# A change to a kernel

A Trainium2 kernel in Tile. Each change is traced through the code before it is run; then its result is given, and at the end why.

## The inputs

From the reference program:

~~~python
D_MODEL = 1024
BATCH = 1
SEQ = 2048
DEPTH = 1
CHUNK = 64
Q_BLOCK = 128
EPS = 1e-6
SB_HEADS = 8
SB_HEAD_DIM = 64
SB_WIDTH = SB_HEADS * SB_HEAD_DIM
MLA_HEADS = 8
MLA_NOPE_DIM = 64
MLA_ROPE_DIM = 32
MLA_V_DIM = 64
MLA_Q_LORA = 384
MLA_KV_LORA = 256
MLA_QK_DIM = MLA_NOPE_DIM + MLA_ROPE_DIM
MLA_WIDTH = MLA_HEADS * MLA_V_DIM
ROPE_THETA = 10000.0
N_BRANCH = 2
IN_SPLIT_SIZES = (SB_WIDTH, SB_WIDTH, SB_WIDTH, SB_WIDTH,
                  MLA_Q_LORA, MLA_KV_LORA, MLA_ROPE_DIM, MLA_WIDTH,
                  N_BRANCH * D_MODEL)
IN_COLS = sum(IN_SPLIT_SIZES)
kernel_name = "hybrid_stickbreaking_mla_gated_block"
_drawn_inputs = setup_inputs
def setup_inputs(seed: int = 0) -> dict:
    key = jax.random.key(seed)
    ks = jax.random.split(key, 16)
    f32 = jnp.float32
    def nrm(k, shape, fan_in):
        return jax.random.normal(k, shape, f32) * (fan_in ** -0.5)
    def gain(k, n):
        return 1.0 + 0.01 * jax.random.normal(k, (DEPTH, n), f32)
    return {
        "x": jax.random.normal(ks[0], (BATCH, SEQ, D_MODEL), f32),
        "norm_in_g": gain(ks[1], D_MODEL),
        "w_in": nrm(ks[2], (DEPTH, D_MODEL, IN_COLS), D_MODEL),
        "b_gate": 0.1 * jax.random.normal(ks[3], (DEPTH, N_BRANCH * D_MODEL), f32),
        "q_norm_g": gain(ks[4], MLA_Q_LORA),
        "w_q_up": nrm(ks[5], (DEPTH, MLA_Q_LORA, MLA_HEADS * MLA_QK_DIM), MLA_Q_LORA),
        "kv_norm_g": gain(ks[6], MLA_KV_LORA),
        "w_kv_up": nrm(ks[7], (DEPTH, MLA_KV_LORA, MLA_HEADS * (MLA_NOPE_DIM + MLA_V_DIM)), MLA_KV_LORA),
        "w_o_sb": nrm(ks[8], (DEPTH, SB_WIDTH, D_MODEL), SB_WIDTH),
        "w_o_mla": nrm(ks[9], (DEPTH, MLA_WIDTH, D_MODEL), MLA_WIDTH),
        "w_out": nrm(ks[10], (DEPTH, D_MODEL, D_MODEL), D_MODEL),
        "norm_f_g": 1.0 + 0.01 * jax.random.normal(ks[11], (D_MODEL,), f32),
    }
def setup_inputs(seed=0):
    import zlib
    import numpy as np
    out = dict(_drawn_inputs(seed))
    spreads = {}
    factors = {'norm_in_g': 8.0, 'b_gate': 7.292, 'q_norm_g': 8.0, 'kv_norm_g': 8.0, 'norm_f_g': 5.653}
    for name, (base, spread) in spreads.items():
        noise = np.random.default_rng([zlib.crc32(name.encode()), seed]).standard_normal(out[name].shape)
        drawn = base * np.exp(spread * noise) if base else spread * noise
        out[name] = __import__('jax').numpy.asarray(drawn.astype(out[name].dtype))
    for name, factor in factors.items():
        out[name] = (out[name] * factor).astype(out[name].dtype)
    return out
~~~

## The kernel

This version passes the check below. Parts that the changes do not touch are left out, as marked.

~~~python
from contextlib import ExitStack
import numpy as np
import concourse.bass as bass
import concourse.tile as tile
from concourse import mybir
F32 = mybir.dt.float32
F16 = mybir.dt.float16
AF = mybir.ActivationFunctionType
ALU = mybir.AluOpType
AX = mybir.AxisListType
P = 128
S = 2048
D = 1024
NB = S // P
KD = D // P
H = 8
WB = 384
EPS = 1e-6
HS = 2.0 ** 10
WS = 2.0 ** 14
PS = 2.0 ** 14
QS = 2.0 ** -20
TINY = 1e-30
NEG = -3.0e38
PLAN = [17] * 8 + [10] * 7 + [2]
SCALES = ("g", 5)
TAIL = {5: "g0", 7: "g1", 9: "m0", 12: "m1"}
def block_kernel(tc, x, norm_in_g, w_in, w_ck, b_gate, q_norm_g, w_q_up, kv_norm_g, w_kv_up,
                 w_o_sb, w_o_mla, w_out, norm_f_g, rope, out):
    nc = tc.nc
    V, A, G, T, SP = nc.vector, nc.scalar, nc.gpsimd, nc.tensor, nc.sync
    with ExitStack() as ctx:
        const = ctx.enter_context(tc.tile_pool(name="const", bufs=1))
        big = ctx.enter_context(tc.tile_pool(name="big", bufs=1))
        wctx = ctx.enter_context(ExitStack())
        wst = wctx.enter_context(tc.tile_pool(name="wst", bufs=2, side="right"))
        sm = ctx.enter_context(tc.tile_pool(name="sm", bufs=6))
        dram = ctx.enter_context(tc.tile_pool(name="dram", bufs=1, space=bass.MemoryType.DRAM))
        qk_d = [dram.tile([P, NB, 6, 128], F16, name=f"qkd{b}") for b in range(H // 2)]
        v_d = [dram.tile([P, NB, 2, 128], F16, name=f"vd{b}") for b in range(H // 2)]
        mq_d = [dram.tile([P, NB, 4, 3, 128], F16, name=f"mqd{g}") for g in range(2)]
        mk_d = dram.tile([P, NB, H + 1, 128], F16, name="mkd")
        mv_d = dram.tile([P, NB, H, 128], F16, name="mvd")
        o_d = dram.tile([P, NB, 1024], F32, name="od")
        g_d = [dram.tile([P, 3072], F32, name=f"gd{i}") for i in range(NB)]
        g_in = const.tile([P, KD], F32, name="g_in")
        g_q = const.tile([P, 3], F32, name="g_q")
        g_kv = const.tile([P, 2], F32, name="g_kv")
        rp = const.tile([P, NB, 64], F32, name="rp")
        mhalf = const.tile([P, 1], F32, name="mhalf")
        SP.dma_start(out=g_in, in_=norm_in_g)
        SP.dma_start(out=g_q, in_=q_norm_g)
        SP.dma_start(out=g_kv, in_=kv_norm_g)
        SP.dma_start(out=rp, in_=rope)
        V.memset(mhalf, -0.5)
        def largest_square(g, n, name):
            a = const.tile([P, 1], F32, name=name)
            t = const.tile([P, n], F32, name=name + "t")
            V.tensor_tensor(out=t, in0=g, in1=g, op=ALU.mult)
            V.tensor_reduce(out=a, in_=t, axis=AX.X, op=ALU.max)
            return a
# ... lines 62 to 64 left out
        wjunk = const.tile([P, 1024], mybir.dt.bfloat16, name="wjunk")
        def inv_rms(ssq, c1, c0, f):
            V.tensor_scalar(out=f, in0=ssq, scalar1=c1, scalar2=c0, op0=ALU.mult, op1=ALU.add)
            G.tensor_tensor(out=f, in0=f, in1=mhalf, op=ALU.pow)
        def bound_of(ss, g2, m, rm):
            V.tensor_reduce(out=m, in_=ss, axis=AX.X, op=ALU.add)
            if g2 is not None:
                V.tensor_tensor(out=m, in0=m, in1=g2, op=ALU.mult)
            G.partition_all_reduce(m, m, P, bass.bass_isa.ReduceOp.max)
            V.tensor_scalar(out=m, in0=m, scalar1=TINY, scalar2=None, op0=ALU.max)
            G.tensor_tensor(out=rm, in0=m, in1=mhalf, op=ALU.pow)
            V.tensor_tensor(out=m, in0=m, in1=rm, op=ALU.mult)
        def prep_w(src, kk, n, g, g2, name):
            m = const.tile([P, 1], F32, name=f"m_{name}")
            am = sm.tile([P, KD], F32, name="am", tag="am")
            kh = 4 if kk == 8 else kk
            st = []
            for k0 in range(0, kk, kh):
                s = wst.tile([P, 4 * WB], F32, name="wf", tag="wf")[:, 0:kh * n].rearrange("p (k c) -> p k c", c=n)
                SP.dma_start(out=s, in_=src[:, k0:k0 + kh, :])
                for k in range(0, kh, 2):
                    A.activation(out=wjunk[:, 0:2 * n], in_=s[:, k:k + 2, :].rearrange("p k c -> p (k c)"), func=AF.Square,
                                 accum_out=am[:, (k0 + k) // 2:(k0 + k) // 2 + 1])
                st.append(s)
            gs = sm.tile([P, KD], F32, name="gs", tag="gs")
            rm = sm.tile([P, 1], F32, name="rm", tag="rm")
            bound_of(am[:, 0:kk // 2], g2, m, rm)
            V.tensor_scalar(out=gs[:, 0:kk], in0=g, scalar1=rm, scalar2=WS, op0=ALU.mult, op1=ALU.mult)
            hi = wst.tile([P, 8 * WB], F16, name="wh", tag="wh")[:, 0:kk * n].rearrange("p (k c) -> p k c", c=n)
            lo = wst.tile([P, 8 * WB], F16, name="wl", tag="wl")[:, 0:kk * n].rearrange("p (k c) -> p k c", c=n)
            for k in range(kk):
                s = st[k // kh][:, k % kh, :]
                A.activation(out=hi[:, k, :], in_=s, func=AF.Copy, scale=gs[:, k:k + 1])
                V.scalar_tensor_tensor(out=lo[:, k, :], in0=s, scalar=gs[:, k:k + 1], in1=hi[:, k, :],
                                       op0=ALU.mult, op1=ALU.subtract)
            return hi, lo, m
        def split(src, scale, hi, lo):
            A.activation(out=hi, in_=src, func=AF.Copy, scale=scale)
            V.scalar_tensor_tensor(out=lo, in0=src, scalar=scale, in1=hi, op0=ALU.mult, op1=ALU.subtract)
        def gemm(ps, xh, xl, wh, wl, kk, first=True, last=True):
            for k in range(kk):
                T.matmul(out=ps, lhsT=xh(k), rhs=wh(k), start=(k == 0), stop=False)
                T.matmul(out=ps, lhsT=xh(k), rhs=wl(k), start=False, stop=False)
                T.matmul(out=ps, lhsT=xl(k), rhs=wh(k), start=False, stop=(k == kk - 1))
        tps = []
        with ExitStack() as tctx:
            actx = tctx.enter_context(ExitStack())
            psum = actx.enter_context(tc.tile_pool(name="psum", bufs=2, space=bass.MemoryType.PSUM))
            un = actx.enter_context(tc.tile_pool(name="un", bufs=3))
            kvp = actx.enter_context(tc.tile_pool(name="kvp", bufs=3))
            one = actx.enter_context(tc.tile_pool(name="one", bufs=1))
            rctx = wctx.enter_context(ExitStack())
            rows = rctx.enter_context(tc.tile_pool(name="rows", bufs=2, side="right"))
            more = []
            count = [0]
            def ps_mm():
                return psum.tile([P, 512], F32, name="mm", tag="mm")
            def ps_z():
                return psum.tile([P, 1024], F32, name="z", tag="z")
            def ps_av():
                return psum.tile([P, 512], F32, name="av", tag="av")
            hT = [big.tile([P, 2 * KD, S // 2], F16, name=f"hT{a}", tag=f"big{a}") for a in range(2)]
            junk = one.tile([P, WB], mybir.dt.bfloat16, name="junk")
            def u_tile():
                return un.tile([P, 1032], F32, name="U", tag="U")
            def b_tile():
                return un.tile([P, 1032], F32, name="B", tag="B")
            def hl_tile(n):
                count[0] += 1
                pool, bufs = (more[0], 3) if more and count[0] % 5 % 2 == 0 else (un, 2)
                return pool.tile([P, 2048], F16, name="hl", tag="hl", bufs=bufs)[:, 0:2 * n]
            def hlT_tile():
                pool, bufs = (more[0], 3) if more and count[0] % 5 % 2 == 0 else (un, 2)
                return pool.tile([P, 16, 128], F16, name="hlT", tag="hlT", bufs=bufs)
            for i in range(NB):
                xt = (b_tile() if i % 2 else u_tile())[:, 0:1024]
                SP.dma_start(out=xt, in_=x[i * P:(i + 1) * P, :])
                hl = (hlT_tile().rearrange("p a c -> p (a c)") if i % 2 else hl_tile(1024))
                ssq = sm.tile([P, 1], F32, name="ssq", tag="ssq")
                f = sm.tile([P, 1], F32, name="f", tag="f")
                A.activation(out=hl[:, 0:1024], in_=xt, func=AF.Square, accum_out=ssq)
                inv_rms(ssq, HS ** -2 / D, EPS * HS ** -2, f)
                split(xt, f, hl[:, 0:1024], hl[:, 1024:2048])
                SP.dma_start_transpose(out=hT[i // 8][:, :, i % 8 * P:(i % 8 + 1) * P], in_=hl)
            def proj(ps, i, wh, wl):
                hi = hT[i // 8][:, :, i % 8 * P:(i % 8 + 1) * P]
                gemm(ps, lambda k: hi[:, k, :], lambda k: hi[:, KD + k, :],
                     lambda k: wh[:, k, :], lambda k: wl[:, k, :], KD)
            def sb_prep(hp):
                wh, wl, m = prep_w(w_in[hp], KD, WB, g_in, g2_in, f"sb{hp}")
                zc = const.tile([P, 1], F32, name=f"zc{hp}")
                nzc = const.tile([P, 1], F32, name=f"nzc{hp}")
                of = const.tile([P, 1], F32, name=f"of{hp}")
                V.tensor_scalar(out=zc, in0=m, scalar1=m, scalar2=2.0 ** -11, op0=ALU.mult, op1=ALU.mult)
                V.tensor_scalar(out=nzc, in0=zc, scalar1=-1.0, scalar2=None, op0=ALU.mult)
                V.tensor_scalar(out=of, in0=m, scalar1=2.0 ** -4 / PS, scalar2=None, op0=ALU.mult)
                return wh, wl, zc, nzc, of
            def sb_project(hp, pre):
                wh, wl = pre[0:2]
                for i in range(NB):
                    ps = ps_mm()[:, 0:WB]
                    proj(ps, i, wh, wl)
                    r = rows.tile([P, 1536], F16, name="r", tag="r", bufs=3)
# ... lines 168 to 171 left out
                    rt = rows.tile([P, 12, 128], F16, name="rt", tag="rt", bufs=3)
# ... lines 173 to 176 left out
            def av_chunk(av, hl, vt, blk0, n, first, last):
                nb = n // P
                t = hlT_tile()
                SP.dma_start_transpose(out=t[:, 0:2 * nb, :], in_=hl)
                for j in range(nb):
                    v = vt[blk0 // 8][:, blk0 % 8 + j, :]
                    T.matmul(out=av[:, 0:64], lhsT=t[:, j, :], rhs=v[:, 0:64],
                             start=(first and j == 0), stop=False)
                    T.matmul(out=av[:, 0:64], lhsT=t[:, j, :], rhs=v[:, 64:128], start=False, stop=False)
                    T.matmul(out=av[:, 0:64], lhsT=t[:, nb + j, :], rhs=v[:, 0:64],
                             start=False, stop=(last and j == nb - 1))
            def o_group(col):
                cur = {}
                def put(av, f, i):
                    if i % 4 == 0:
                        cur["t"] = kvp.tile([P, 4, 64], F32, name="ot", tag="ot", bufs=2)
                    o = cur["t"][:, i % 4, :]
                    A.activation(out=o, in_=av[:, 0:64], func=AF.Copy, scale=f)
                    if i % 4 == 3:
                        SP.dma_start(out=o_d[:, i - 3:i + 1, col:col + 64], in_=cur["t"])
                return put
            def kv_tiles(ks, vs):
                kt, vt = [], []
                for src, dst, nm in ((ks, kt, "kt"), (vs, vt, "vt")):
                    for a in range(2):
                        t = kvp.tile([P, 8, 128], F16, name=nm, tag=nm, bufs=3)
                        SP.dma_start(out=t, in_=src[:, 8 * a:8 * a + 8, :])
                        dst.append(t)
                return kt, vt
            def chunks(i):
                L = S - i * P
                return [(0, L)] if i >= 8 else [(0, L - 1024), (L - 1024, 1024)]
            def scores(z, kt, stats, b0, n, extra=None):
                subs = [(s, min(512, n - s)) for s in range(0, n, 512)]
                mats = [(st, kt) for st in stats] + ([extra] if extra else [])
                for a, (st, mv) in enumerate(mats):
                    half, o = mv[b0 // 8], b0 % 8
                    for s, c in subs:
                        T.matmul(out=z[:, s:s + c], lhsT=st,
                                 rhs=half[:, o + s // P:o + (s + c) // P, :].rearrange("p a b -> p (a b)"),
                                 start=(a == 0), stop=(a == len(mats) - 1))
            def sb_units(h, pre):
                zc, nzc, of = pre[2:5]
                kt, vt = kv_tiles(qk_d[h // 2][:, :, h % 2, :], v_d[h // 2][:, :, h % 2, :])
                put = o_group(h * 64)
                for i in range(NB):
                    if i % 4 == 0:
                        qt4 = kvp.tile([P, 4, 3, 128], F16, name="qt", tag="qt", bufs=2)
                        SP.dma_start(out=qt4[:, :, 0, :], in_=qk_d[h // 2][:, i:i + 4, 2 + h % 2, :])
                        SP.dma_start(out=qt4[:, :, 1, :], in_=qk_d[h // 2][:, i:i + 4, 4 + h % 2, :])
                    qt = qt4[:, i % 4].rearrange("p a c -> p (a c)")
                    av = ps_av()
                    prev = None
                    cks = chunks(i)
                    for ci, (c0, n) in enumerate(cks):
                        z = ps_z()
                        scores(z, kt, [qt[:, 0:128], qt[:, 128:256]], i + c0 // P, n)
                        U, B = u_tile(), b_tile()
                        A.activation(out=U[:, 1:n + 1], in_=z[:, 0:n], func=AF.Sigmoid, scale=nzc)
                        A.activation(out=B[:, 0:n], in_=z[:, 0:n], func=AF.Sigmoid, scale=zc)
                        if ci == 0:
                            G.affine_select(out=U[:, 1:129], in_=U[:, 1:129], pattern=[[1, 128]], base=0,
                                            channel_multiplier=-1, compare_op=ALU.is_gt, fill=1.0)
                            G.affine_select(out=B[:, 0:128], in_=B[:, 0:128], pattern=[[1, 128]], base=0,
                                            channel_multiplier=-1, compare_op=ALU.is_gt, fill=0.0)
                            G.memset(U[:, 0:1], PS)
                        else:
                            V.tensor_copy(out=U[:, 0:1], in_=prev)
                        V.tensor_tensor_scan(out=U[:, 1:n + 1], data0=U[:, 1:n + 1], data1=U[:, 1:n + 1],
                                             initial=U[:, 0:1], op0=ALU.mult, op1=ALU.bypass)
                        prev = U[:, n:n + 1]
                        V.tensor_tensor(out=B[:, 0:n], in0=B[:, 0:n], in1=U[:, 0:n], op=ALU.mult)
                        hl = hl_tile(n)
                        hi, lo = hl[:, 0:n], hl[:, n:2 * n]
                        A.copy(out=hi, in_=B[:, 0:n])
                        V.tensor_tensor(out=lo, in0=B[:, 0:n], in1=hi, op=ALU.subtract)
                        av_chunk(av, hl, vt, i + c0 // P, n, ci == 0, ci == len(cks) - 1)
                    put(av, of, i)
                    yield
            def normed_ct(i, wh, wl, n, nk, m24, m14, cdim):
                ps = ps_mm()[:, 0:n]
                proj(ps, i, wh, wl)
                ssq = sm.tile([P, 1], F32, name="ssq", tag="ssq")
                f = sm.tile([P, 1], F32, name="f", tag="f")
                A.activation(out=junk[:, 0:cdim], in_=ps[:, 0:cdim], func=AF.Square, scale=m24, accum_out=ssq)
                inv_rms(ssq, 1.0 / cdim, EPS, f)
                V.tensor_tensor(out=f, in0=f, in1=m14, op=ALU.mult)
                c = rows.tile([P, 768], F16, name="c", tag="c")
                split(ps[:, 0:cdim], f, c[:, 0:cdim], c[:, cdim:2 * cdim])
                ct = rows.tile([P, 6, 128], F16, name="ct", tag="ct")
                SP.dma_start_transpose(out=ct[:, 0:2 * nk, :], in_=c[:, 0:2 * cdim])
                return ps, ct
            def scaled(m, e, name):
                t = const.tile([P, 1], F32, name=name)
                V.tensor_scalar(out=t, in0=m, scalar1=e, scalar2=None, op0=ALU.mult)
                return t
            def rotate(ps3, i, res):
                a = ps3.shape[1]
                t = sm.tile([P, 4, 32], F32, name="rt1", tag="rt1", bufs=2)[:, 0:a, :]
                c = rp[:, i, 0:32].unsqueeze(1).broadcast_to([P, a, 32])
                s0 = rp[:, i, 32:48].unsqueeze(1).broadcast_to([P, a, 16])
                s1 = rp[:, i, 48:64].unsqueeze(1).broadcast_to([P, a, 16])
                V.tensor_tensor(out=res, in0=ps3, in1=c, op=ALU.mult)
                V.tensor_tensor(out=t[:, :, 0:16], in0=ps3[:, :, 16:32], in1=s0, op=ALU.mult)
                V.tensor_tensor(out=t[:, :, 16:32], in0=ps3[:, :, 0:16], in1=s1, op=ALU.mult)
                V.tensor_tensor(out=res, in0=res, in1=t, op=ALU.add)
            def prep_up(w, kk, n, g, g2, name):
                wv = w.rearrange("(k p) e -> p k e", p=P)
                m = const.tile([P, 1], F32, name=f"m_{name}")
                am = sm.tile([P, KD], F32, name="am", tag="am")
                hn = n // 2
                st = []
                for c in range(2):
                    s = wst.tile([P, 4 * WB], F32, name="wf", tag="wf")[:, 0:kk * hn].rearrange("p (k c) -> p k c", c=hn)
                    SP.dma_start(out=s, in_=wv[:, :, c * hn:(c + 1) * hn])
                    for k in range(kk):
                        A.activation(out=wjunk[:, 0:hn], in_=s[:, k, :], func=AF.Square,
                                     accum_out=am[:, c * kk + k:c * kk + k + 1])
                    st.append(s)
                gs = sm.tile([P, KD], F32, name="gs", tag="gs")
                rm = sm.tile([P, 1], F32, name="rm", tag="rm")
                bound_of(am[:, 0:2 * kk], g2, m, rm)
                V.tensor_scalar(out=gs[:, 0:kk], in0=g, scalar1=rm, scalar2=WS, op0=ALU.mult, op1=ALU.mult)
                hi = wst.tile([P, 8 * WB], F16, name="wh", tag="wh")[:, 0:kk * n].rearrange("p (k c) -> p k c", c=n)
                lo = wst.tile([P, 8 * WB], F16, name="wl", tag="wl")[:, 0:kk * n].rearrange("p (k c) -> p k c", c=n)
                for c in range(2):
                    for k in range(kk):
                        split(st[c][:, k, :], gs[:, k:k + 1], hi[:, k, c * hn:(c + 1) * hn], lo[:, k, c * hn:(c + 1) * hn])
                return hi, lo, m
            def up(ct, nk, uh, ul, hn):
                z = ps_z()
                for c in range(2):
                    gemm(z[:, c * 512:c * 512 + hn], lambda k: ct[:, k, :], lambda k: ct[:, nk + k, :],
                         lambda k: uh[:, k, c * hn:(c + 1) * hn], lambda k: ul[:, k, c * hn:(c + 1) * hn], nk)
                return z
            def mq_prep():
                wh, wl, mcq = prep_w(w_in[4], KD, 384, g_in, g2_in, "cq")
                uh, ul, mq = prep_up(w_q_up, 3, 768, g_q, g2_q, "qu")
                m24, m14 = scaled(mcq, 2.0 ** -24, "cq24"), scaled(mcq, 2.0 ** -14, "cq14")
                return wh, wl, uh, ul, mq, m24, m14
            def mq_project(pre):
                wh, wl, uh, ul, mq, m24, m14 = pre
                for i in range(NB):
                    _, ct = normed_ct(i, wh, wl, 384, 3, m24, m14, 384)
                    z = up(ct, 3, uh, ul, 384)
                    for g in range(2):
                        zg = z[:, g * 512:g * 512 + 384].rearrange("p (h c) -> p h c", h=4)
                        r = rows.tile([P, 1536], F16, name="r", tag="r", bufs=3)
                        rv = r.rearrange("p (h c) -> p h c", h=4)
                        split(zg[:, :, 0:64], QS, rv[:, :, 0:64], rv[:, :, 64:128])
                        V.tensor_copy(out=rv[:, :, 128:256].rearrange("p h (l c) -> p h l c", l=2),
                                      in_=rv[:, :, 0:128].rearrange("p h (l c) -> p h l c", l=2)[:, :, ::-1, :])
                        rr = sm.tile([P, 4, 32], F32, name="rr", tag="rr", bufs=2)
                        rotate(zg[:, :, 64:96], i, rr)
                        rb = rr.unsqueeze(2).broadcast_to([P, 4, 2, 32])
                        rh = rv[:, :, 256:320].rearrange("p h (l c) -> p h l c", l=2)
                        rl = rv[:, :, 320:384].rearrange("p h (l c) -> p h l c", l=2)
                        A.copy(out=rh, in_=rb)
                        V.tensor_tensor(out=rl, in0=rb, in1=rh, op=ALU.subtract)
                        rt = rows.tile([P, 12, 128], F16, name="rt", tag="rt", bufs=3)
# ... lines 337 to 339 left out
            def mk_prep(mq):
# ... lines 341 to 343 left out
                mk = const.tile([P, 1], F32, name="mk")
                rmk = const.tile([P, 1], F32, name="rmk")
                fkn = const.tile([P, 1], F32, name="fkn")
                fkr = const.tile([P, 1], F32, name="fkr")
                V.tensor_tensor(out=mk, in0=mck, in1=mkv, op=ALU.max)
                V.reciprocal(out=rmk, in_=mk)
                V.tensor_scalar(out=fkn, in0=mkv, scalar1=rmk, scalar2=QS, op0=ALU.mult, op1=ALU.mult)
                V.tensor_scalar(out=fkr, in0=mck, scalar1=rmk, scalar2=None, op0=ALU.mult)
                mzc = const.tile([P, 1], F32, name="mzc")
                V.tensor_scalar(out=mzc, in0=mk, scalar1=mq, scalar2=float(2.0 ** -8 / np.sqrt(96.0)),
                                op0=ALU.mult, op1=ALU.mult)
                mof = scaled(mkv, 2.0 ** -4 / PS, "mof")
                return wh, wl, uh, ul, m24, m14, fkn, fkr, mzc, mof
            def mk_project(pre):
                wh, wl, uh, ul, m24, m14, fkn, fkr = pre[0:8]
                for i in range(NB):
                    ps, ct = normed_ct(i, wh, wl, 288, 2, m24, m14, 256)
                    r = rows.tile([P, 1536], F16, name="r", tag="r", bufs=3)
                    rr = sm.tile([P, 4, 32], F32, name="rr", tag="rr", bufs=2)
# ... lines 363 to 372 left out
                    rvt = rows.tile([P, 1536], F16, name="r", tag="r", bufs=3)[:, 0:1024].rearrange("p (h l c) -> p h l c", h=8, l=2)
                    split(zv[:, :, 1, :], QS, rvt[:, :, 0, :], rvt[:, :, 1, :])
                    rt = rows.tile([P, 12, 128], F16, name="rt", tag="rt", bufs=3)
# ... lines 376 to 379 left out
            m3 = one.tile([P, NB, 128], F16, name="m3")
            def mla_units(h, pre):
                mzc = pre[8]
                if h == 0:
                    SP.dma_start(out=m3, in_=mk_d[:, :, 8, :])
                kt, vt = kv_tiles(mk_d[:, :, h, :], mv_d[:, :, h, :])
                put = o_group(512 + h * 64)
                for i in range(NB):
                    if i % 4 == 0:
                        qt4 = kvp.tile([P, 4, 3, 128], F16, name="qt", tag="qt", bufs=2)
                        SP.dma_start(out=qt4.rearrange("p i a c -> p i (a c)"),
                                     in_=mq_d[h // 4][:, i:i + 4, h % 4].rearrange("p i a c -> p i (a c)"))
                    qt = qt4[:, i % 4].rearrange("p a c -> p (a c)")
                    av = ps_av()
                    cks = chunks(i)
                    mx = sm.tile([P, 4], F32, name="mx", tag="mx")
                    ls = sm.tile([P, 2], F32, name="ls", tag="ls")
                    G.memset(mx, NEG)
                    zs = []
                    for ci, (c0, n) in enumerate(cks):
                        z = ps_z()
                        scores(z, kt, [qt[:, 0:128], qt[:, 128:256]], i + c0 // P, n, (qt[:, 256:384], [m3[:, 0:8, :], m3[:, 8:16, :]]))
                        Z = u_tile() if ci == 0 else b_tile()
                        lo_c = 64 if ci == 0 else 0
                        if ci == 0:
                            G.memset(Z[64:128, 0:64], NEG)
                            V.tensor_scalar(out=Z[0:64, 0:64], in0=z[0:64, 0:64], scalar1=mzc[0:64], scalar2=None,
                                            op0=ALU.mult, op1=ALU.max, accum_out=mx[0:64, 2:3])
                        V.tensor_scalar(out=Z[:, lo_c:n], in0=z[:, lo_c:n], scalar1=mzc, scalar2=None,
                                        op0=ALU.mult, op1=ALU.max, accum_out=mx[:, ci:ci + 1])
                        zs.append(Z)
                    nb = sm.tile([P, 1], F32, name="nb", tag="nb")
                    V.tensor_reduce(out=nb, in_=mx, axis=AX.X, op=ALU.max, negate=True)
                    for ci, (c0, n) in enumerate(cks):
                        Z = zs[ci]
                        A.activation(out=Z[:, 0:n], in_=Z[:, 0:n], func=AF.Exp, bias=nb, accum_out=ls[:, ci:ci + 1])
                        hl = hl_tile(n)
                        hi, lo = hl[:, 0:n], hl[:, n:2 * n]
                        A.activation(out=hi, in_=Z[:, 0:n], func=AF.Copy, scale=PS)
                        V.scalar_tensor_tensor(out=lo, in0=Z[:, 0:n], scalar=PS, in1=hi,
                                               op0=ALU.mult, op1=ALU.subtract)
                        av_chunk(av, hl, vt, i + c0 // P, n, ci == 0, ci == len(cks) - 1)
                    f = sm.tile([P, 1], F32, name="fo", tag="fo")
                    if len(cks) == 2:
                        V.tensor_tensor(out=ls[:, 0:1], in0=ls[:, 0:1], in1=ls[:, 1:2], op=ALU.add)
                    V.reciprocal(out=f, in_=ls[:, 0:1])
                    put(av, f, i)
                    yield
            def gate_prep(b):
                c0 = b * WB
                wh, wl, m = prep_w(w_in[5 + b], KD, WB, g_in, g2_in, f"gt{b}")
                mf = scaled(m, 2.0 ** -24, f"gt24{b}")
                bc = max(0, 1024 - c0)
                bt = None
                if bc < WB:
                    bt = wst.tile([P, WB], F32, name="bt", tag="bt")
                    SP.dma_start(out=bt[:, bc:WB], in_=b_gate[0:1, c0 + bc - 1024:c0 + WB - 1024].broadcast_to([P, WB - bc]))
                return wh, wl, mf, bc, bt, c0
            def gate_project(pre, part):
                wh, wl, mf, bc, bt, c0 = pre
                for i in part:
                    ps = ps_mm()[:, 0:WB]
                    proj(ps, i, wh, wl)
                    go = kvp.tile([P, WB], F32, name="go", tag="go", bufs=2)
                    if bc > 0:
                        A.activation(out=go[:, 0:min(bc, WB)], in_=ps[:, 0:min(bc, WB)], func=AF.Copy, scale=mf)
                    if bc < WB:
                        V.scalar_tensor_tensor(out=go[:, bc:WB], in0=ps[:, bc:WB], scalar=mf, in1=bt[:, bc:WB],
                                               op0=ALU.mult, op1=ALU.add)
                    SP.dma_start(out=g_d[i][:, c0:c0 + WB], in_=go)
                    yield
            pre = {}
            prepare = {
                "sb": sb_prep, "mq": lambda b: mq_prep(), "mk": lambda b: mk_prep(pre["mq", 0][4]), "g": gate_prep}
            project = {
                "sb": sb_project, "mq": lambda b, p: mq_project(p), "mk": lambda b, p: mk_project(p),
                "g": lambda b, p: gate_project(p, range(NB)),
                "ga": lambda b, p: gate_project(p, range(8)), "gb": lambda b, p: gate_project(p, range(8, 16))}
            steps = [("sb", b) for b in range(4)] + [("mq", 0), ("mk", 0)] + [("g", b) for b in range(6)]
            steps += [("ga", 6), ("ga", 7), ("gb", 6), ("gb", 7)]
            def prep(j):
                if j < len(steps):
                    kind, b = steps[j]
                    kind = kind[0:1] if kind[0] == "g" else kind
                    if (kind, b) not in pre:
                        pre[kind, b] = prepare[kind](b)
            def tail_scale(ws, name):
                m = const.tile([P, 1], F32, name=f"m_{name}")
                am = const.tile([P, 8], F32, name=f"am_{name}")
                V.memset(am, 0.0)
                j = 0
                for w in ws:
                    wv = w.rearrange("(k p) e -> p k e", p=P)
                    for k in range(wv.shape[1]):
                        s = wst.tile([P, 4 * WB], F32, name="wf", tag="wf")[:, 0:1024]
                        SP.dma_start(out=s, in_=wv[:, k, :])
                        A.activation(out=wjunk[:, 0:1024], in_=s, func=AF.Square, accum_out=am[:, j:j + 1])
                        j += 1
                r = const.tile([P, 1], F32, name=f"r_{name}")
# ... lines 479 to 481 left out
            def resident(j, ws):
                t = big.tile([P, 16, 1024], F16, name=f"WHL{j}", tag=f"big{j}")
                k0 = 0
                for w, r in ws:
                    wv = w.rearrange("(k p) e -> p k e", p=P)
                    for k in range(wv.shape[1]):
                        s = wst.tile([P, 4 * WB], F32, name="wf", tag="wf")[:, 0:1024]
                        SP.dma_start(out=s, in_=wv[:, k, :])
                        split(s, r, t[:, k0, :], t[:, 8 + k0, :])
                        k0 += 1
                return t[:, 0:8, :], t[:, 8:16, :]
            W = {}
            def scales():
                mow = const.tile([P, 1], F32, name="mow")
                m_o, r_o = tail_scale([w_o_sb, w_o_mla], "wo")
                m_w, r_w = tail_scale([w_out], "wout")
                V.tensor_scalar(out=mow, in0=m_o, scalar1=m_w, scalar2=2.0 ** -56, op0=ALU.mult, op1=ALU.mult)
                W["s"] = r_o, r_w, mow
            def dense_stream():
                prep(0)
                for j, (kind, b) in enumerate(steps):
                    w = pre[kind[0:1] if kind[0] == "g" else kind, b]
                    for i, _ in enumerate(project[kind](b, w)):
                        if i == 2:
                            prep(j + 1)
                        yield
                    if kind == "mk":
                        rctx.close()
                        more.append(wctx.enter_context(tc.tile_pool(name="more", bufs=3, side="right", reuse_waits="tile")))
                    if (kind, b) == SCALES:
                        scales()
                    if (kind, b) == ("ga", 7):
                        W["o"] = resident(0, [(w_o_sb, W["s"][0]), (w_o_mla, W["s"][0])])
                W["w"] = resident(1, [(w_out, W["s"][1])])
                wctx.close()
                more.clear()
            ds = dense_stream()
            def ps_y():
                return tps[1].tile([P, 512], F32, name="y") if tps else ps_mm()
            def ps_yo():
                return tps[0].tile([P, 512], F32, name="yo") if tps else ps_mm()
            tl = []
            def tail_pool(i):
                return tl[i // 2 % 2]
            def token_split(tp, u, name):
                am = sm.tile([P, 1], F32, name=f"am{name}", tag=f"am{name}")
                r = sm.tile([P, 1], F32, name=f"r{name}", tag=f"r{name}")
                V.tensor_reduce(out=am, in_=u, axis=AX.X, op=ALU.max, apply_absolute_value=True)
                V.tensor_scalar(out=am, in0=am, scalar1=TINY, scalar2=None, op0=ALU.max)
                V.reciprocal(out=r, in_=am)
                V.tensor_scalar(out=r, in0=r, scalar1=PS, scalar2=None, op0=ALU.mult)
                hl = tp.tile([P, 2048], F16, name=f"hl{name}", bufs=1)
                split(u, r, hl[:, 0:1024], hl[:, 1024:2048])
                ut = tp.tile([P, 16, 128], F16, name=f"ut{name}", bufs=2 if name == "a" else 1)
                SP.dma_start_transpose(out=ut, in_=hl)
                return ut, am
            def gated(i):
                tp = tail_pool(i)
                gt = tp.tile([P, 3072], F32, name="gt")
                ot = tp.tile([P, 1024], F32, name="ot2", bufs=1)
                xt = tp.tile([P, 1024], F32, name="xt")
                SP.dma_start(out=gt, in_=g_d[i])
                SP.dma_start(out=ot, in_=o_d[:, i, :])
                SP.dma_start(out=xt, in_=x[i * P:(i + 1) * P, :])
                V.tensor_tensor(out=ot[:, 0:512], in0=ot[:, 0:512], in1=gt[:, 0:512], op=ALU.mult)
                V.scalar_tensor_tensor(out=ot[:, 512:1024], in0=ot[:, 512:1024], scalar=pre["mk", 0][9], in1=gt[:, 512:1024],
                                       op0=ALU.mult, op1=ALU.mult)
                A.activation(out=gt, in_=gt, func=AF.Sigmoid)
                V.tensor_tensor(out=ot, in0=ot, in1=gt[:, 0:1024], op=ALU.mult)
                ut, am1 = token_split(tp, ot, "a")
                return gt, xt, ut, am1
            def merged(i, gt, xt, ut, am1):
                tp = tail_pool(i)
                for br in range(2):
                    for n in range(2):
                        z = ps_y()
                        ws = slice(n * 512, (n + 1) * 512)
                        gs = gt[:, 1024 * (br + 1) + n * 512:1024 * (br + 1) + (n + 1) * 512]
                        gemm(z, lambda k: ut[:, 4 * br + k, :], lambda k: ut[:, 8 + 4 * br + k, :],
                             lambda k: W["o"][0][:, 4 * br + k, ws], lambda k: W["o"][1][:, 4 * br + k, ws], 4)
                        V.tensor_tensor(out=gs, in0=z, in1=gs, op=ALU.mult)
                mg = gt[:, 1024:2048]
                V.tensor_tensor(out=mg, in0=mg, in1=gt[:, 2048:3072], op=ALU.add)
                mt, am2 = token_split(tp, mg, "b")
                f = sm.tile([P, 1], F32, name="fy", tag="fy")
                V.tensor_scalar(out=f, in0=am2, scalar1=am1, scalar2=W["s"][2], op0=ALU.mult, op1=ALU.mult)
                xo = xt
                for n in range(2):
                    ps = ps_yo()
                    gemm(ps, lambda k: mt[:, k, :], lambda k: mt[:, 8 + k, :],
                         lambda k: W["w"][0][:, k, n * 512:(n + 1) * 512],
                         lambda k: W["w"][1][:, k, n * 512:(n + 1) * 512], 8)
                    V.scalar_tensor_tensor(out=xo[:, n * 512:(n + 1) * 512], in0=ps, scalar=f,
                                           in1=xt[:, n * 512:(n + 1) * 512], op0=ALU.mult, op1=ALU.add)
                ssq = sm.tile([P, 1], F32, name="ssq", tag="ssq")
                fi = sm.tile([P, 1], F32, name="f", tag="f")
                A.activation(out=wjunk, in_=xo, func=AF.Square, accum_out=ssq)
                inv_rms(ssq, 1.0 / D, EPS, fi)
                V.scalar_tensor_tensor(out=xo, in0=xo, scalar=fi, in1=W["gf"], op0=ALU.mult, op1=ALU.mult)
                SP.dma_start(out=out[i * P:(i + 1) * P, :], in_=xo)
            def advance(n):
                for _ in range(n):
                    next(ds, None)
            ahead = {}
            def tail_step(w):
                if not tl:
                    advance(10 ** 6)
                    tl.append(tctx.enter_context(tc.tile_pool(name="tl0", bufs=2, side="right", reuse_waits="tile")))
                    W["gf"] = tl[0].tile([P, D], F32, name="gf", bufs=1)
                    SP.dma_start(out=W["gf"], in_=norm_f_g.broadcast_to([P, D]))
                i = int(w[1:])
                if w[0] == "g":
                    ahead[i] = gated(i)
                else:
                    merged(i, *ahead.pop(i))
            advance(NB)
            for h in range(2 * H):
                it = sb_units(h, pre["sb", h // 2]) if h < H else mla_units(h - H, pre["mk", 0])
                tot = sum(S - i * P for i in range(NB))
                cum, done = 0, 0
                for i, _ in enumerate(it):
                    cum += S - i * P
                    want = PLAN[h] * cum // tot
                    advance(want - done)
                    done = want
                    if h == 2 * H - 1 and i in TAIL:
                        tail_step(TAIL[i])
            actx.close()
            tl.append(tctx.enter_context(tc.tile_pool(name="tl1", bufs=2, reuse_waits="tile")))
            for name, bufs in (("tpo", 2), ("tpy", 6)):
                tps.append(tctx.enter_context(tc.tile_pool(name=name, bufs=bufs, space=bass.MemoryType.PSUM, reuse_waits="tile")))
            done = len([w for w in TAIL.values() if w[0] == "m"])
            for i in range(done, NB):
                for j in range(i, min(i + 3, NB)):
                    if j not in ahead:
                        ahead[j] = gated(j)
                merged(i, *ahead.pop(i))
def _rope_rows():
    half = 16
    inv = (np.float32(10000.0) ** (-np.arange(half, dtype=np.float32) / np.float32(half))).astype(np.float32)
    ang = np.arange(S, dtype=np.float32)[:, None] * inv[None, :]
    c, s = np.cos(ang), np.sin(ang)
    t = np.concatenate([c, c, -s, s], axis=1).astype(np.float32) * np.float32(QS)
    return np.ascontiguousarray(t[::-1].reshape(NB, P, 64).transpose(1, 0, 2))
def kernel(x, norm_in_g, w_in, b_gate, q_norm_g, w_q_up, kv_norm_g, w_kv_up,
           w_o_sb, w_o_mla, w_out, norm_f_g):
    import concourse.bacc as _bacc
    from concourse.bass_utils import run_bass_kernel_spmd as _run
    def cols(g):
        return np.ascontiguousarray(np.asarray(g).reshape(-1, P).T)
    def rowblock(a):
        return a.reshape(KD, P, -1).transpose(1, 0, 2)
# ... lines 634 to 636 left out
    blocks = [np.concatenate([e[c + b * 128:c + (b + 1) * 128] for c in (1024, 512, 0)]) for b in range(4)]
    blocks += [e[2048:2432]] + [gates[b * WB:(b + 1) * WB] for b in range(8)]
    ins = [
        ("x", np.ascontiguousarray(np.asarray(x)[0, ::-1])),
# ... lines 641 to 649 left out
        ("w_o_mla", np.asarray(w_o_mla)[0]),
        ("w_out", np.asarray(w_out)[0]),
        ("norm_f_g", np.asarray(norm_f_g).reshape(1, D)),
        ("rope", _rope_rows()),
    ]
    nc = _bacc.Bacc("TRN2", target_bir_lowering=False, num_devices=1)
    arrays, args = {}, []
    for name, a in ins:
        a = np.ascontiguousarray(a)
        arrays[f"in_{name}_dram"] = a
        args.append(nc.dram_tensor(f"in_{name}_dram", a.shape, mybir.dt.from_np(a.dtype), kind="ExternalInput").ap())
    args.append(nc.dram_tensor("out_0_dram", (S, D), F32, kind="ExternalOutput").ap())
# ... lines 662 to 667 left out
~~~

## The check

Each version is built for the chip and then run in the instruction-level simulator with its race detector on. The run must end, and the outputs must be finite and agree with the reference within bounds. A version can fail by a data race, a semaphore race, a deadlock, NaN or inf, wrong values, a read of memory that it has not written, or a refusal by the build. The simulator fills memory that was never written with NaN and refuses most reads of bytes that still belong to an earlier tile. Tile gives a tile its slot at its first write; tiles of one tag take their slots in the order in which the code first writes them, while other ready work may be reordered; a deadlock over slots is found when the kernel is built.

## Change 1, to the kernel above

~~~diff
--- before.py
+++ after.py
@@ -22,9 +22,9 @@
 QS = 2.0 ** -20
 TINY = 1e-30
 NEG = -3.0e38
-PLAN = [17] * 8 + [10] * 7 + [2]
+PLAN = [17] * 8 + [9] * 8
 SCALES = ("g", 5)
-TAIL = {5: "g0", 7: "g1", 9: "m0", 12: "m1"}
+TAIL = {2: "l0 w", 3: "g0", 6: "l1 g1 y0", 9: "y1"}
 def block_kernel(tc, x, norm_in_g, w_in, w_ck, b_gate, q_norm_g, w_q_up, kv_norm_g, w_kv_up,
                  w_o_sb, w_o_mla, w_out, norm_f_g, rope, out):
     nc = tc.nc
@@ -32,7 +32,9 @@
     with ExitStack() as ctx:
         const = ctx.enter_context(tc.tile_pool(name="const", bufs=1))
         big = ctx.enter_context(tc.tile_pool(name="big", bufs=1))
-        wctx = ctx.enter_context(ExitStack())
+        fctx = ctx.enter_context(ExitStack())
+        wfp = fctx.enter_context(tc.tile_pool(name="wfp", bufs=2, side="right"))
+        wctx = fctx.enter_context(ExitStack())
         wst = wctx.enter_context(tc.tile_pool(name="wst", bufs=2, side="right"))
         sm = ctx.enter_context(tc.tile_pool(name="sm", bufs=6))
         dram = ctx.enter_context(tc.tile_pool(name="dram", bufs=1, space=bass.MemoryType.DRAM))
@@ -80,7 +82,7 @@
             kh = 4 if kk == 8 else kk
             st = []
             for k0 in range(0, kk, kh):
-                s = wst.tile([P, 4 * WB], F32, name="wf", tag="wf")[:, 0:kh * n].rearrange("p (k c) -> p k c", c=n)
+                s = wfp.tile([P, 4 * WB], F32, name="wf", tag="wf")[:, 0:kh * n].rearrange("p (k c) -> p k c", c=n)
                 SP.dma_start(out=s, in_=src[:, k0:k0 + kh, :])
                 for k in range(0, kh, 2):
                     A.activation(out=wjunk[:, 0:2 * n], in_=s[:, k:k + 2, :].rearrange("p k c -> p (k c)"), func=AF.Square,
@@ -287,7 +289,7 @@
                 hn = n // 2
                 st = []
                 for c in range(2):
-                    s = wst.tile([P, 4 * WB], F32, name="wf", tag="wf")[:, 0:kk * hn].rearrange("p (k c) -> p k c", c=hn)
+                    s = wfp.tile([P, 4 * WB], F32, name="wf", tag="wf")[:, 0:kk * hn].rearrange("p (k c) -> p k c", c=hn)
                     SP.dma_start(out=s, in_=wv[:, :, c * hn:(c + 1) * hn])
                     for k in range(kk):
                         A.activation(out=wjunk[:, 0:hn], in_=s[:, k, :], func=AF.Square,
@@ -471,7 +473,7 @@
                 for w in ws:
                     wv = w.rearrange("(k p) e -> p k e", p=P)
                     for k in range(wv.shape[1]):
-                        s = wst.tile([P, 4 * WB], F32, name="wf", tag="wf")[:, 0:1024]
+                        s = wfp.tile([P, 4 * WB], F32, name="wf", tag="wf")[:, 0:1024]
                         SP.dma_start(out=s, in_=wv[:, k, :])
                         A.activation(out=wjunk[:, 0:1024], in_=s, func=AF.Square, accum_out=am[:, j:j + 1])
                         j += 1
@@ -485,7 +487,7 @@
                 for w, r in ws:
                     wv = w.rearrange("(k p) e -> p k e", p=P)
                     for k in range(wv.shape[1]):
-                        s = wst.tile([P, 4 * WB], F32, name="wf", tag="wf")[:, 0:1024]
+                        s = wfp.tile([P, 4 * WB], F32, name="wf", tag="wf")[:, 0:1024]
                         SP.dma_start(out=s, in_=wv[:, k, :])
                         split(s, r, t[:, k0, :], t[:, 8 + k0, :])
                         k0 += 1
@@ -512,7 +514,6 @@
                         scales()
                     if (kind, b) == ("ga", 7):
                         W["o"] = resident(0, [(w_o_sb, W["s"][0]), (w_o_mla, W["s"][0])])
-                W["w"] = resident(1, [(w_out, W["s"][1])])
                 wctx.close()
                 more.clear()
             ds = dense_stream()
@@ -535,44 +536,57 @@
                 ut = tp.tile([P, 16, 128], F16, name=f"ut{name}", bufs=2 if name == "a" else 1)
                 SP.dma_start_transpose(out=ut, in_=hl)
                 return ut, am
+            ahead = {}
+            def load(i):
+                tp = tail_pool(i)
+                ga = tp.tile([P, 1024], F32, name="ga", bufs=1)
+                gl = tp.tile([P, 2048], F32, name="gl")
+                xt = tp.tile([P, 1024], F32, name="xt", bufs=1 + i // 2 % 2)
+                SP.dma_start(out=ga, in_=g_d[i][:, 0:1024])
+                SP.dma_start(out=gl, in_=g_d[i][:, 1024:3072])
+                SP.dma_start(out=xt, in_=x[i * P:(i + 1) * P, :])
+                ahead[i] = [ga, gl, xt]
             def gated(i):
+                if i not in ahead:
+                    load(i)
+                tp, ga, gl = tail_pool(i), *ahead[i][0:2]
+                ot = tp.tile([P, 1024], F32, name="ot2", bufs=1)
+                SP.dma_start(out=ot, in_=o_d[:, i, :])
+                V.tensor_tensor(out=ot[:, 0:512], in0=ot[:, 0:512], in1=ga[:, 0:512], op=ALU.mult)
+                V.scalar_tensor_tensor(out=ot[:, 512:1024], in0=ot[:, 512:1024], scalar=pre["mk", 0][9], in1=ga[:, 512:1024],
+                                       op0=ALU.mult, op1=ALU.mult)
+                A.activation(out=ga, in_=ga, func=AF.Sigmoid)
+                V.tensor_tensor(out=ot, in0=ot, in1=ga, op=ALU.mult)
+                A.activation(out=gl, in_=gl, func=AF.Sigmoid)
+                ahead[i] += token_split(tp, ot, "a")
+            def merge(i):
                 tp = tail_pool(i)
-                gt = tp.tile([P, 3072], F32, name="gt")
-                ot = tp.tile([P, 1024], F32, name="ot2", bufs=1)
-                xt = tp.tile([P, 1024], F32, name="xt")
-                SP.dma_start(out=gt, in_=g_d[i])
-                SP.dma_start(out=ot, in_=o_d[:, i, :])
-                SP.dma_start(out=xt, in_=x[i * P:(i + 1) * P, :])
-                V.tensor_tensor(out=ot[:, 0:512], in0=ot[:, 0:512], in1=gt[:, 0:512], op=ALU.mult)
-                V.scalar_tensor_tensor(out=ot[:, 512:1024], in0=ot[:, 512:1024], scalar=pre["mk", 0][9], in1=gt[:, 512:1024],
-                                       op0=ALU.mult, op1=ALU.mult)
-                A.activation(out=gt, in_=gt, func=AF.Sigmoid)
-                V.tensor_tensor(out=ot, in0=ot, in1=gt[:, 0:1024], op=ALU.mult)
-                ut, am1 = token_split(tp, ot, "a")
-                return gt, xt, ut, am1
-            def merged(i, gt, xt, ut, am1):
-                tp = tail_pool(i)
+                ga, gl, xt, ut, am1 = ahead[i]
                 for br in range(2):
                     for n in range(2):
                         z = ps_y()
                         ws = slice(n * 512, (n + 1) * 512)
-                        gs = gt[:, 1024 * (br + 1) + n * 512:1024 * (br + 1) + (n + 1) * 512]
+                        gs = gl[:, 1024 * br + n * 512:1024 * br + (n + 1) * 512]
                         gemm(z, lambda k: ut[:, 4 * br + k, :], lambda k: ut[:, 8 + 4 * br + k, :],
                              lambda k: W["o"][0][:, 4 * br + k, ws], lambda k: W["o"][1][:, 4 * br + k, ws], 4)
                         V.tensor_tensor(out=gs, in0=z, in1=gs, op=ALU.mult)
-                mg = gt[:, 1024:2048]
-                V.tensor_tensor(out=mg, in0=mg, in1=gt[:, 2048:3072], op=ALU.add)
-                mt, am2 = token_split(tp, mg, "b")
+                mg = gl[:, 0:1024]
+                V.tensor_tensor(out=mg, in0=mg, in1=gl[:, 1024:2048], op=ALU.add)
+                ahead[i] += token_split(tp, mg, "b")
+            def finish(i):
+                if "gf" not in W:
+                    W["gf"] = tl[-1].tile([P, D], F32, name="gf", bufs=1)
+                    SP.dma_start(out=W["gf"], in_=norm_f_g.broadcast_to([P, D]))
+                ga, gl, xo, ut, am1, mt, am2 = ahead.pop(i)
                 f = sm.tile([P, 1], F32, name="fy", tag="fy")
                 V.tensor_scalar(out=f, in0=am2, scalar1=am1, scalar2=W["s"][2], op0=ALU.mult, op1=ALU.mult)
-                xo = xt
                 for n in range(2):
                     ps = ps_yo()
                     gemm(ps, lambda k: mt[:, k, :], lambda k: mt[:, 8 + k, :],
                          lambda k: W["w"][0][:, k, n * 512:(n + 1) * 512],
                          lambda k: W["w"][1][:, k, n * 512:(n + 1) * 512], 8)
                     V.scalar_tensor_tensor(out=xo[:, n * 512:(n + 1) * 512], in0=ps, scalar=f,
-                                           in1=xt[:, n * 512:(n + 1) * 512], op0=ALU.mult, op1=ALU.add)
+                                           in1=xo[:, n * 512:(n + 1) * 512], op0=ALU.mult, op1=ALU.add)
                 ssq = sm.tile([P, 1], F32, name="ssq", tag="ssq")
                 fi = sm.tile([P, 1], F32, name="f", tag="f")
                 A.activation(out=wjunk, in_=xo, func=AF.Square, accum_out=ssq)
@@ -582,18 +596,17 @@
             def advance(n):
                 for _ in range(n):
                     next(ds, None)
-            ahead = {}
+            ops = []
             def tail_step(w):
                 if not tl:
                     advance(10 ** 6)
                     tl.append(tctx.enter_context(tc.tile_pool(name="tl0", bufs=2, side="right", reuse_waits="tile")))
-                    W["gf"] = tl[0].tile([P, D], F32, name="gf", bufs=1)
-                    SP.dma_start(out=W["gf"], in_=norm_f_g.broadcast_to([P, D]))
-                i = int(w[1:])
-                if w[0] == "g":
-                    ahead[i] = gated(i)
-                else:
-                    merged(i, *ahead.pop(i))
+                for o in w.split():
+                    ops.append(o)
+                    if o == "w":
+                        W["w"] = resident(1, [(w_out, W["s"][1])])
+                    else:
+                        {"l": load, "g": gated, "y": merge, "o": finish}[o[0]](int(o[1:]))
             advance(NB)
             for h in range(2 * H):
                 it = sb_units(h, pre["sb", h // 2]) if h < H else mla_units(h - H, pre["mk", 0])
@@ -610,12 +623,13 @@
             tl.append(tctx.enter_context(tc.tile_pool(name="tl1", bufs=2, reuse_waits="tile")))
             for name, bufs in (("tpo", 2), ("tpy", 6)):
                 tps.append(tctx.enter_context(tc.tile_pool(name=name, bufs=bufs, space=bass.MemoryType.PSUM, reuse_waits="tile")))
-            done = len([w for w in TAIL.values() if w[0] == "m"])
-            for i in range(done, NB):
+            for i in range(NB):
                 for j in range(i, min(i + 3, NB)):
-                    if j not in ahead:
-                        ahead[j] = gated(j)
-                merged(i, *ahead.pop(i))
+                    if f"g{j}" not in ops:
+                        tail_step(f"g{j}")
+                for o in ("y", "o"):
+                    if f"{o}{i}" not in ops:
+                        tail_step(f"{o}{i}")
 def _rope_rows():
     half = 16
     inv = (np.float32(10000.0) ** (-np.arange(half, dtype=np.float32) / np.float32(half))).astype(np.float32)
~~~

### Trace

1. The hunks, in order.
 - PLAN's last eight entries become 9. TAIL becomes `{2: "l0 w", 3: "g0", 6: "l1 g1 y0", 9: "y1"}`.
 - A new right-side pool `wfp` sits below `wst`, and four `wf` tiles move to it (`prep_w`, `prep_up`, `tail_scale`, `resident`).
 - `resident(1, ...)` leaves `dense_stream` and goes to `tail_step`.
 - `gated`/`merged` become `load`, `gated`, `merge` and `finish`. Tag `gt` splits into `ga` (bufs 1) and `gl` (bufs 2). `xt` gets `bufs=1 + i // 2 % 2`, and `gf` is made at the first `finish`.
 - `tail_step` parses words and records them in `ops`; the last loop issues what is missing.

2. PLAN: does each step still meet its prerequisites? The stream has 64 + 32 + 96 + 32 = 224 yields. `advance(NB)` gives 16, the eight stick-breaking heads 136, and the last eight 72, so 224; the old sum is 16+136+70+2 = 224. At h=8 the stream stands at 152, past `mk`, which ends at 96. At the start of h=15 it stands at 215; at i=2 the tail step drains it with `advance(10 ** 6)`. By then `scales()` (near 192) and `resident(0, ...)` (near 208) are traced, so `W["s"]` and `W["o"]` exist. The old resident position came after `ga 7`, and it is unchanged.

3. Moved `resident(1, ...)`: does it overwrite hT[1] too early? Tag `big1` has one slot, held by hT[1], whose last readers are the `gb` projections. `advance(10 ** 6)` precedes the `for o in w.split()` loop, so all those matmuls are traced before the new tile is written, and Tile delays the write until they release it. Its staging uses `wfp`, which `wctx.close()` does not close, since `wfp` belongs to `fctx`. `W["w"]` is first read by `finish`, after the last head.

4. Pool stacking and space on the right. `wf` is 4*384*4 = 6144 bytes, two slots: 12288. `wst` keeps wh and wl, 4 * 6144 = 24576, plus `bt` 2*1536 = 3072, so 27648; the sum is the old 39936. `more` is 6 * 4096 = 24576. The old peak with `more` is 64512.
 tl0 now holds ga 4096, gl 16384, xt 4096 (for i in {0,1,4,5,...}, `i // 2 % 2` is 0), ot2 4096, hla 4096, uta 8192, hlb 4096, utb 4096: 49152. With `wfp` below it that is 61440, below 64512. `gf` is not in tl0, as `finish` first runs after tl1 was appended and `tl[-1]` is tl1.
 tl1: ga 4096, gl 16384, xt 8192, ot2 4096, hla 4096, uta 8192, hlb 4096, utb 4096, gf 4096: 57344. The old tl1 was gt 24576, ot2 4096, xt 8192, hla 4096, uta 8192, hlb and utb 8192: 57344 too. Closing order is LIFO: tl0 is closed by `tctx` before `fctx` closes `wfp`.

5. Is `o_d` written before it is read? `g0` now runs at i=3, against 5 before. `put` stores at `if i % 4 == 3`, for blocks `i - 3:i + 1`, and `put(av, of/f, i)` stands before `yield`. At i=3 the DMA of blocks 0..3 for head 15 is traced before the tail step. `g1` at i=6 reads block 1, also stored. The dram tile carries the dependency. `load(0)` at i=2 reads only `g_d` and `x`, and `g_d` is complete after the drain.

6. Names and shapes. `load` stores `[ga, gl, xt]`; `gated` adds (ut, am), five; `merge` unpacks five and adds (mt, am2), seven; `finish` unpacks seven, in the order ga, gl, xo, ut, am1, mt, am2. Gate columns: `g_d[i][:, 0:1024]` in ga and 1024:3072 in gl, so the slice `1024 * br + n * 512` equals the old slice shifted by 1024. `ot` is multiplied by raw ga, then ga becomes its sigmoid, then multiplied again: the old arithmetic. `gl` is fully sigmoided before `merge` reads it. `in1=xo` with out xo is the old aliasing, since xo was xt. All operands are SBUF or one PSUM operand on VectorE, which the Trainium skill's PSUM page allows.

7. Slots held across code order: can `y1` before `o0` lock up? `utb` has bufs 1 in tl0. `y0` writes mt(0), read by `finish(0)`, traced only after the last head. `y1` at i=9 needs the same slot, so its transpose cannot start until `finish(0)`'s matmuls end. Does `finish(0)` need anything behind that transpose? It reads mt(0), am2(0), am1(0), `W["s"][2]`, `W["w"]`, gf, xt(0), mhalf, and PSUM from `tpo`. `tpo` and `tpy` reuse banks of `psum`; the `mm` tiles of `y1` are released by the `V.tensor_tensor` reads of z, before the second split. hlb(1) waits only for the transpose of hlb(0). No edge returns from mt(1) to `finish(0)`. The delayed transpose can be emitted after it, as other ready work may go ahead.

8. The same question for `xt`, bufs 1. `l1` at i=6 loads xt(1), while xt(0) lives until the output DMA of `finish(0)`. xt(1) is read only by `finish(1)`. `g1` and `y1` use ga, gl, ot and ut; none waits on xt(1). Both transfers use the SP queue: were xt(1) queued first it would block `finish(0)`'s store, but a tile receives its slot at its first write, and that slot is free only after the store; the store has no path from xt(1). Within the tag the order 0, 1, 4, 5 matches the finishes 0, 1, 4, 5.
 In the last loop, i=3 issues g5 while xt(4) waits for `o4` at i=4. `y4` and `o4` need gl(4), ut(4), utb (released by o1), and PSUM tiles ordered y3, o3, y4, o4; g5 holds none of them.

9. Other tags. `ga` bufs 1: ga(0) ends in `gated(0)`, before `l1`. At i=2, g4 needs gl(0), released by `y0`. At i=3, g5 needs gl(1), whose last reader is the split in `y1`; that write goes to hlb(1), whose slot depends only on the transpose of hlb(0). uta has two slots: ut(0) and ut(1) end in y0 and y1. tl1: at i=4, g6 needs gl(2) and xt(2), both done by o2; g7 needs those of 3, done by o3. The tail's `sm` tags have six slots, at most about three or four are live.

10. Last loop: `ops` contains g0, g1, y0, y1; i=0 issues g2 and o0, i=1 issues g3 and o1, i=2 issues g4, y2, o2; i=15 issues y15, o15. Every block is finished once. After i=2 of head 15, `more` is empty and `hl_tile` takes `un` slots, a path that `hl_tile` had before.

11. Left out, among others: parts of `tail_scale`, `mk_prep` and the projections; the diff's only change in them that shows is the pool of `wf`.

12. Forecast. No step produced a fault. The riskiest accesses are the one-slot `utb` and `xt` of tl0, whose second tiles precede the first tiles' release in code; `finish(0)`'s operand list closes it, as nothing there depends on mt(1) or xt(1). If that failed, a slot deadlock at build would come first. A pass is the likelier result.

Verdict before the run: it passes the check (chance of passing: 73 in 100).

### Result

The version passed the check.

## Why change 1 passed

A near version was refused by the build:

~~~text
ValueError: Not enough space for pool "tl0" with 56 kb per partition, max_allocated=0 in MemoryType.SB. There was 51.3125 kb per partition left
  Pool allocated at kernel.py:597
  line 673, in kernel: block_kernel(tc, *args)
  line 32, in block_kernel: with ExitStack() as ctx:
~~~

From that version to this one:

~~~diff
--- before.py
+++ after.py
@@ -25,5 +25,5 @@
 PLAN = [17] * 8 + [9] * 8
 SCALES = ("g", 5)
-TAIL = {2: "l0 l1 w", 3: "g0", 6: "g1 y0", 9: "y1", 12: "o0"}
+TAIL = {2: "l0 w", 3: "g0", 6: "l1 g1 y0", 9: "y1"}
 def block_kernel(tc, x, norm_in_g, w_in, w_ck, b_gate, q_norm_g, w_q_up, kv_norm_g, w_kv_up,
                  w_o_sb, w_o_mla, w_out, norm_f_g, rope, out):
@@ -540,37 +540,43 @@
             def load(i):
                 tp = tail_pool(i)
-                gt = tp.tile([P, 3072], F32, name="gt")
+                ga = tp.tile([P, 1024], F32, name="ga", bufs=1)
+                gl = tp.tile([P, 2048], F32, name="gl")
                 xt = tp.tile([P, 1024], F32, name="xt", bufs=1 + i // 2 % 2)
-                SP.dma_start(out=gt, in_=g_d[i])
+                SP.dma_start(out=ga, in_=g_d[i][:, 0:1024])
+                SP.dma_start(out=gl, in_=g_d[i][:, 1024:3072])
                 SP.dma_start(out=xt, in_=x[i * P:(i + 1) * P, :])
-                ahead[i] = [gt, xt]
+                ahead[i] = [ga, gl, xt]
             def gated(i):
                 if i not in ahead:
                     load(i)
-                tp, gt = tail_pool(i), ahead[i][0]
+                tp, ga, gl = tail_pool(i), *ahead[i][0:2]
                 ot = tp.tile([P, 1024], F32, name="ot2", bufs=1)
                 SP.dma_start(out=ot, in_=o_d[:, i, :])
-                V.tensor_tensor(out=ot[:, 0:512], in0=ot[:, 0:512], in1=gt[:, 0:512], op=ALU.mult)
-                V.scalar_tensor_tensor(out=ot[:, 512:1024], in0=ot[:, 512:1024], scalar=pre["mk", 0][9], in1=gt[:, 512:1024],
+                V.tensor_tensor(out=ot[:, 0:512], in0=ot[:, 0:512], in1=ga[:, 0:512], op=ALU.mult)
+                V.scalar_tensor_tensor(out=ot[:, 512:1024], in0=ot[:, 512:1024], scalar=pre["mk", 0][9], in1=ga[:, 512:1024],
                                        op0=ALU.mult, op1=ALU.mult)
-                A.activation(out=gt, in_=gt, func=AF.Sigmoid)
-                V.tensor_tensor(out=ot, in0=ot, in1=gt[:, 0:1024], op=ALU.mult)
+                A.activation(out=ga, in_=ga, func=AF.Sigmoid)
+                V.tensor_tensor(out=ot, in0=ot, in1=ga, op=ALU.mult)
+                A.activation(out=gl, in_=gl, func=AF.Sigmoid)
                 ahead[i] += token_split(tp, ot, "a")
             def merge(i):
                 tp = tail_pool(i)
-                gt, xt, ut, am1 = ahead[i]
+                ga, gl, xt, ut, am1 = ahead[i]
                 for br in range(2):
                     for n in range(2):
                         z = ps_y()
                         ws = slice(n * 512, (n + 1) * 512)
-                        gs = gt[:, 1024 * (br + 1) + n * 512:1024 * (br + 1) + (n + 1) * 512]
+                        gs = gl[:, 1024 * br + n * 512:1024 * br + (n + 1) * 512]
                         gemm(z, lambda k: ut[:, 4 * br + k, :], lambda k: ut[:, 8 + 4 * br + k, :],
                              lambda k: W["o"][0][:, 4 * br + k, ws], lambda k: W["o"][1][:, 4 * br + k, ws], 4)
                         V.tensor_tensor(out=gs, in0=z, in1=gs, op=ALU.mult)
-                mg = gt[:, 1024:2048]
-                V.tensor_tensor(out=mg, in0=mg, in1=gt[:, 2048:3072], op=ALU.add)
+                mg = gl[:, 0:1024]
+                V.tensor_tensor(out=mg, in0=mg, in1=gl[:, 1024:2048], op=ALU.add)
                 ahead[i] += token_split(tp, mg, "b")
             def finish(i):
-                gt, xo, ut, am1, mt, am2 = ahead.pop(i)
+                if "gf" not in W:
+                    W["gf"] = tl[-1].tile([P, D], F32, name="gf", bufs=1)
+                    SP.dma_start(out=W["gf"], in_=norm_f_g.broadcast_to([P, D]))
+                ga, gl, xo, ut, am1, mt, am2 = ahead.pop(i)
                 f = sm.tile([P, 1], F32, name="fy", tag="fy")
                 V.tensor_scalar(out=f, in0=am2, scalar1=am1, scalar2=W["s"][2], op0=ALU.mult, op1=ALU.mult)
@@ -596,6 +602,4 @@
                     advance(10 ** 6)
                     tl.append(tctx.enter_context(tc.tile_pool(name="tl0", bufs=2, side="right", reuse_waits="tile")))
-                    W["gf"] = tl[0].tile([P, D], F32, name="gf", bufs=1)
-                    SP.dma_start(out=W["gf"], in_=norm_f_g.broadcast_to([P, D]))
                 for o in w.split():
                     ops.append(o)
~~~

The place that the message names is the right-side space for `tl0`; `wfp` (2 × 6144 = 12288 bytes) now stays open beneath it. In the near version `tl0` held `gt` 24576, `gf` 4096, `xt` 4096, `ot2` 4096, `hla` 4096, `uta` 8192, `hlb` 4096 and `utb` 4096. That is 57344 bytes, the 56 kb of the message, against 51.3125 kb left.

Here `ga = tp.tile([P, 1024], F32, name="ga", bufs=1)` gives the first third one slot instead of two, which saves 4096 bytes. `W["gf"] = tl[-1].tile([P, D], F32, name="gf", bufs=1)` puts `gf` in `tl1`, saving another 4096. `tl0` is 49152 bytes, 48 KiB.

TAIL matters too. With `12: "o0"` kept, the first `finish` would run while `tl0` is the only entry in `tl`, so `gf` would make it 52 KiB, above 51.3125 (not run). `tl1` stays at 57344: one `ga` slot less, `gf` more.

One slot for `ga` is safe because its last use is `V.tensor_tensor(out=ot, in0=ot, in1=ga, op=ALU.mult)` inside `gated`. The rule, that a pool must fit what is left per partition, comes from the message.

On a chip. No chip run of this version is shown, and a pass in the simulator leaves that open.

The trace in hindsight. The forecast was right. Step 4 decided it: its 49152 bytes recount, and 61440 with `wfp` lies below the earlier 64512 with `more`. It also placed `gf` in `tl1`, one of the two moves that the near version lacked.

Step 8 is false at "xt(4) waits for `o4`" if that means a wait for a slot; it holds only in the sense that xt(4) keeps its slot until `o4`. The slot that xt(4) needs belongs to xt(1) and is freed by `o1`, already issued when g4 comes at i=2; it is xt(5), from g5 at i=3, that waits for `o4`. The conclusion survives, since `y4` and `o4` read nothing of g5.

The pass settles, for the build and the simulator, the doubts of steps 7 to 9 over one-slot `utb`, `xt` and `ga`. Step 11 marks its left-out lines and rests nothing on them.

To carry over. When a change keeps a staging pool open under a later pool, add up the later pool tag by tag with its `bufs`. For a tile made at first use, find which pool is last in the list when that use is traced.
